# Parking a second extra expert half in the residual buffer, and rebuilding the scaled residual later from the normalised rows

A Trainium2 kernel in raw Bass, reviewed for correctness before it was run.

## The reference

~~~python
import numpy as np
import jax, jax.numpy as jnp
from jax import lax
D_MODEL = 2048
BATCH = 1
SEQ = 256
DEPTH = 1
CHUNK = 64
D_MIX = D_MODEL
D_A = D_MIX // 2
D_B = D_MIX // 4
D_C = D_MIX - D_A - D_B
CONV_A = 3
GMLP_BLOCK = 128
HEADS_B = 4
HEAD_DIM_B = D_B // HEADS_B
CONV_C = 31
D_IN = 3 * D_A + 2 * D_B + 2 * D_C
N_EXPERTS = 32
N_GROUPS = 8
EXPERTS_PER_GROUP = N_EXPERTS // N_GROUPS
TOP_K = 2
D_EXPERT = D_MODEL // 4
MOE_BLOCK = 256
LN_EPS = 1e-5
DEEPNORM_ALPHA = (2 * DEPTH) ** 0.25
DEEPNORM_BETA = (8 * DEPTH) ** -0.25
kernel_name = "hybrid_conv_gmlp_conformer_grouped_moe_deepnorm"
def layer_norm(x, g, b):
    xf = x.astype(jnp.float32)
    mu = jnp.mean(xf, axis=-1, keepdims=True)
    var = jnp.mean(jnp.square(xf - mu), axis=-1, keepdims=True)
    y = (xf - mu) * lax.rsqrt(var + LN_EPS) * g.astype(jnp.float32) + b.astype(jnp.float32)
    return y.astype(x.dtype)
def causal_dwconv(x, w):
    k, c = w.shape
    return lax.conv_general_dilated(
        x, w[:, None, :].astype(x.dtype), window_strides=(1,), padding=[(k - 1, 0)],
        dimension_numbers=("NWC", "WIO", "NWC"), feature_group_count=c)
def spatial_mask(dtype):
    pos = np.arange(GMLP_BLOCK) // CHUNK
    return jnp.asarray(pos[None, :] <= pos[:, None], dtype=dtype)
def hybrid_mixer(x, w_in, conv_a, gate_ws, gate_bs, ln_v_g, ln_v_b,
                 conv_c, conv_c_b, ln_c_g, ln_c_b, w_out):
    bsz, seq, _ = x.shape
    h = jnp.einsum("bsd,de->bse", x, w_in)
    cuts = [int(c) for c in np.cumsum([D_A, D_A, D_A, D_B, D_B, D_C])]
    b_gate, c_gate, xa, u, v, ca, cg = jnp.split(h, cuts, axis=-1)
    y_a = b_gate * causal_dwconv(c_gate * xa, conv_a)
    vn = layer_norm(v, ln_v_g, ln_v_b)
    vb = vn.reshape(bsz, seq // GMLP_BLOCK, GMLP_BLOCK, HEADS_B, HEAD_DIM_B)
    ws = gate_ws * spatial_mask(gate_ws.dtype)[None]
    z = jnp.einsum("hij,bnjhd->bnihd", ws, vb) + gate_bs.T[None, None, :, :, None]
    y_b = u * z.reshape(bsz, seq, D_B)
    glu = ca * jax.nn.sigmoid(cg)
    y_c = causal_dwconv(glu, conv_c) + conv_c_b
    y_c = jax.nn.silu(layer_norm(y_c, ln_c_g, ln_c_b))
    y = jnp.concatenate([y_a, y_b, y_c], axis=-1)
    return jnp.einsum("bse,ed->bsd", y, w_out)
def grouped_moe(x, w_router, b_router, w1, w3, w2):
    bsz, seq, d = x.shape
    xt = x.reshape(-1, d)
    t = xt.shape[0]
    s = jax.nn.sigmoid(jnp.einsum("td,de->te", xt.astype(jnp.float32),
                                  w_router.astype(jnp.float32)))
    sel = (s + b_router.astype(jnp.float32)).reshape(t, N_GROUPS, EXPERTS_PER_GROUP)
    group_score = lax.top_k(sel, TOP_K)[0].sum(-1)
    g_idx = jnp.argmax(group_score, axis=-1)
    cand = jnp.take_along_axis(sel, g_idx[:, None, None], axis=1)[:, 0]
    _, local = lax.top_k(cand, TOP_K)
    e_idx = g_idx[:, None] * EXPERTS_PER_GROUP + local
    s_sel = jnp.take_along_axis(s, e_idx, axis=1)
    gates = s_sel / jnp.sum(s_sel, axis=-1, keepdims=True)
    m = t * TOP_K
    flat_e = e_idx.reshape(m)
    flat_t = jnp.arange(m, dtype=jnp.int32) // TOP_K
    flat_g = gates.reshape(m)
    order = jnp.argsort(flat_e)
    se = flat_e[order]
    counts = jnp.bincount(flat_e, length=N_EXPERTS)
    padded = (counts + MOE_BLOCK - 1) // MOE_BLOCK * MOE_BLOCK
    pend = jnp.cumsum(padded)
    pstart = pend - padded
    start = jnp.cumsum(counts) - counts
    dest = pstart[se] + jnp.arange(m) - start[se]
    n_blocks = -(-m // MOE_BLOCK) + N_EXPERTS
    p = n_blocks * MOE_BLOCK
    slot_t = jnp.full((p,), t, jnp.int32).at[dest].set(flat_t[order])
    slot_g = jnp.zeros((p,), jnp.float32).at[dest].set(flat_g[order])
    blk_e = jnp.minimum(jnp.searchsorted(pend, jnp.arange(n_blocks) * MOE_BLOCK, side="right"),
                        N_EXPERTS - 1)
    x_pad = jnp.concatenate([xt, jnp.zeros((1, d), xt.dtype)], axis=0)
    def expert_block(args):
        tok, e = args
        xb = x_pad[tok]
        hb = jax.nn.silu(xb @ w1[e]) * (xb @ w3[e])
        return hb @ w2[e]
    y_slots = lax.map(expert_block, (slot_t.reshape(n_blocks, MOE_BLOCK), blk_e))
    y_slots = y_slots.reshape(p, d) * slot_g[:, None].astype(y_slots.dtype)
    y = jax.ops.segment_sum(y_slots, slot_t, num_segments=t + 1)[:t]
    return y.reshape(bsz, seq, d)
def setup_inputs(seed: int = 0) -> dict:
    key = jax.random.key(seed)
    ks = jax.random.split(key, 24)
    L, D, E, F = DEPTH, D_MODEL, N_EXPERTS, D_EXPERT
    nrm = lambda k, shape, scale: jax.random.normal(k, shape, jnp.float32) * scale
    return {
        "x": nrm(ks[0], (BATCH, SEQ, D), 1.0),
        "ln_in_g": 1.0 + nrm(ks[1], (D,), 0.02),
        "ln_in_b": nrm(ks[2], (D,), 0.02),
        "w_in": nrm(ks[3], (L, D, D_IN), D ** -0.5),
        "conv_a": nrm(ks[4], (L, CONV_A, D_A), CONV_A ** -0.5),
        "gate_ws": nrm(ks[5], (L, HEADS_B, GMLP_BLOCK, GMLP_BLOCK), GMLP_BLOCK ** -0.5),
        "gate_bs": 1.0 + nrm(ks[6], (L, HEADS_B, GMLP_BLOCK), 0.1),
        "ln_v_g": 1.0 + nrm(ks[7], (L, D_B), 0.02),
        "ln_v_b": nrm(ks[8], (L, D_B), 0.02),
        "conv_c": nrm(ks[9], (L, CONV_C, D_C), CONV_C ** -0.5),
        "conv_c_b": nrm(ks[10], (L, D_C), 0.02),
        "ln_c_g": 1.0 + nrm(ks[11], (L, D_C), 0.02),
        "ln_c_b": nrm(ks[12], (L, D_C), 0.02),
        "w_out": nrm(ks[13], (L, D_MIX, D), DEEPNORM_BETA * D_MIX ** -0.5),
        "ln1_g": 1.0 + nrm(ks[14], (L, D), 0.02),
        "ln1_b": nrm(ks[15], (L, D), 0.02),
        "w_router": nrm(ks[16], (D, E), D ** -0.5),
        "b_router": nrm(ks[17], (E,), 0.01),
        "w1": nrm(ks[18], (L, E, D, F), D ** -0.5),
        "w3": nrm(ks[19], (L, E, D, F), D ** -0.5),
        "w2": nrm(ks[20], (L, E, F, D), DEEPNORM_BETA * F ** -0.5),
        "ln2_g": 1.0 + nrm(ks[21], (L, D), 0.02),
        "ln2_b": nrm(ks[22], (L, D), 0.02),
    }
def reference(x, ln_in_g, ln_in_b, w_in, conv_a, gate_ws, gate_bs, ln_v_g, ln_v_b,
              conv_c, conv_c_b, ln_c_g, ln_c_b, w_out, ln1_g, ln1_b,
              w_router, b_router, w1, w3, w2, ln2_g, ln2_b):
    h = layer_norm(x, ln_in_g, ln_in_b)
    for l in range(DEPTH):
        mix = hybrid_mixer(h, w_in[l], conv_a[l], gate_ws[l], gate_bs[l], ln_v_g[l], ln_v_b[l],
                           conv_c[l], conv_c_b[l], ln_c_g[l], ln_c_b[l], w_out[l])
        h = layer_norm(DEEPNORM_ALPHA * h + mix, ln1_g[l], ln1_b[l])
        ffn = grouped_moe(h, w_router, b_router, w1[l], w3[l], w2[l])
        h = layer_norm(DEEPNORM_ALPHA * h + ffn, ln2_g[l], ln2_b[l])
    return h
_drawn_inputs = setup_inputs
def setup_inputs(seed=0):
    import zlib
    import numpy as np
    out = dict(_drawn_inputs(seed))
    spreads = {}
    factors = {'ln_v_g': 8.0,
     'ln_v_b': 14.447,
     'conv_c_b': 3.38,
     'ln_c_g': 13.762,
     'ln_c_b': 8.0,
     'ln2_g': 7.641,
     'ln2_b': 7.818}
    for name, (base, spread) in spreads.items():
        noise = np.random.default_rng([zlib.crc32(name.encode()), seed]).standard_normal(out[name].shape)
        drawn = base * np.exp(spread * noise) if base else spread * noise
        out[name] = __import__('jax').numpy.asarray(drawn.astype(out[name].dtype))
    for name, factor in factors.items():
        out[name] = (out[name] * factor).astype(out[name].dtype)
    return out
~~~

## The kernel before

This version passed the check below.

Parts that the change does not touch are left out, as marked.

~~~python
from contextlib import ExitStack
import concourse.bass as bass
from concourse import mybir
P = 128
F32 = mybir.dt.float32
F32R = mybir.dt.float32r
I32 = mybir.dt.int32
ALU = mybir.AluOpType
ACT = mybir.ActivationFunctionType
AX_X = mybir.AxisListType.X
EPS = 1e-5
ALPHA = 2.0 ** 0.25
FAR = 1e30
def hybrid_layer(nc, x, ln_in_g, ln_in_b, w_in, conv_a, gate_ws, gate_bs, ln_v_g, ln_v_b,
                 conv_c, conv_c_b, ln_c_g, ln_c_b, w_out, ln1_g, ln1_b, w_router, b_router,
                 w1, w3, w2, ln2_g, ln2_b, out):
    _, SEQ, D = x.shape
    TT = SEQ // P
    KT = D // P
    TAPS_A, D_A = conv_a.shape[1:]
    TAPS_C, D_C = conv_c.shape[1:]
    HEADS = gate_ws.shape[1]
    BLK = gate_ws.shape[2]
    D_B = ln_v_g.shape[1]
    E = w_router.shape[1]
    FE = w1.shape[3]
    FT = FE // P
    CW = 512
    CT = CW // P
    NG, GE = 8, 4
    CAP = 64
    BLOCKS = SEQ // CAP
    PAIRS = E // 2
    NC = D // CW
    N_IN = w_in.shape[2] // CW
    N_OUT = NC
    N_MIX = N_IN + N_OUT
    STEP_UNITS = 12
    SLOTS = 8
    TWO = 2
    HALF = KT // 2
    SPLIT_FILLS = 32
    EXTRA = SLOTS
    ROW_A = TAPS_C + 3
    ROWS = ROW_A + 2 * TAPS_A
    PAD_A, PAD_C = TAPS_A - 1, TAPS_C - 1
    assert TT == 2 and BLK == P and D_A == 2 * CW and D_B == D_C == CW and HEADS == CT
    assert TWO * STEP_UNITS % SLOTS == 0 and PAIRS % TWO == 0
    UNIT = 4
    UNITS = KT // UNIT
    U_LEN = UNIT * CW
    UNIT_FLOATS = 2 * U_LEN
    assert UNIT_FLOATS == HALF * CW == TT * D
    N_UNITS = N_MIX * UNITS
    SPLITS = 3
    PRODUCTS = ((0, 0), (0, 1), (1, 0))
    GROUPS = KT // 4
# ... lines 58 to 63 left out
    N_FIRST = 4
    assert len(in_cols) == N_IN
    with ExitStack() as ctx:
        def sb(name, shape, dt=F32):
            return ctx.enter_context(nc.sbuf_tensor(name, shape, dt))
        def sem(name):
            return ctx.enter_context(nc.semaphore(name))
# ... lines 71 to 82 left out
        psum = ctx.enter_context(nc.psum_tensor("psum", [P, 8, CW], F32))
# ... lines 84 to 109 left out
                             (1, P)):
            smalls.append(slot0[:, at:at + parts * width].rearrange("p (c s) -> p c s", c=parts))
            at += parts * width
        assert at <= UNIT_FLOATS
        glu, gated_x, rows_all, chan, ws_raw, ws_t, ln_all = smalls
        ln_rows = ln_all[0:2 * KT, 0, :]
        rows = rows_all[0:ROWS, 0, :]
        ln_chan = sb("ln_chan", [P, 4, KT])
        gain = sb("gain", [P, 2, KT])
        scale1 = sb("scale1", [P, TT])
        ident = sb("ident", [P, P])
        ones = sb("ones", [P, P])
        mean_w = sb("mean_w", [P, P])
        before = sb("before", [P, P])
        slot_no = sb("slot_no", [P, 2 * TT, CAP])
        group_key = sb("group_key", [P, TT, NG])
        table_scratch = sb("table_scratch", [P, 2])
        fold = sb("fold", [P, E])
        b_rt = sb("b_rt", [P, E])
# ... lines 129 to 160 left out
        s_x = [sem(f"x_loaded{t}") for t in range(TT)]
        s_small, s_ws, s_g, s_vrow, s_out = (
            sem(n) for n in ("rows_loaded", "ws_loaded", "ln_rows_loaded", "v_rows_loaded", "stored"))
        raw_loaded = [sem(f"raw_unit_loaded{i}") for i in range(UNITS)]
        s_ln, ln_turned, ln_chan_ready = sem("ln_rows_loaded_small"), sem("ln_rows_turned"), sem("ln_chan_ready")
        h_cm_ready = [sem(f"h_channel_major_ready{i}") for i in range(2)]
        in_low_pool = sem("in_low_pool_ready")
        loaded = [sem(f"expert_half_loaded{i}") for i in range(SLOTS)]
        second_rows = [sem(f"late_second_quarters_loaded{i}") for i in range(3)]
        extra_loaded = sem("extra_half_loaded")
        loaded_again = [sem(f"expert_half_loaded_again{i}") for i in range(SLOTS)]
        s_wide, s_third, s_tail = ([sem(f"last_{name}_columns_loaded{f}") for f in range(FT)]
                                   for name in ("wide", "third", "fourth"))
        high_ready, low_ready = sem("high_ready"), sem("low_ready")
        in_high, in_low = sem("in_high_ready"), sem("in_low_ready")
        consts = sem("consts_ready")
        units_done = sem("units_done")
        experts_done = sem("expert_units_done")
        drained = [sem(f"psum_drained{i}") for i in range(3)]
# ... lines 180 to 199 left out
        y_high_ready, gates_done = sem("y_high_ready"), sem("token_gates_ready")
        gather_ready, gather_drained = sem("gather_ready"), sem("gather_drained")
        silu_ready, hidden_ready = sem("silu_ready"), sem("hidden_ready")
        ht_ready, ht_drained = sem("hidden_t_ready"), sem("hidden_t_drained")
        gt_ready, gt_drained = sem("onehot_t_ready"), sem("onehot_t_drained")
        y_ready, y_drained = sem("y_ready"), sem("y_drained")
        comb_ready, comb_added = sem("combined_ready"), sem("combined_added")
        y_out, first_added = sem("y_out"), sem("last_combined_first_tile_added")
        def slot_of(m):
            assert m != EXTRA
            return m if m < EXTRA else (m - 1) % SLOTS
        LATE = STEP_UNITS * PAIRS - SLOTS - 2
        def arrivals(m):
            return 16 * sum(2 if i < SPLIT_FILLS else 1
                            for i in range(m + 1) if i != EXTRA and slot_of(i) == slot_of(m))
        SPREAD_BANKS = (6, 4, 6, 0)
        def quarter_of(m, r):
            if m == EXTRA:
                return (flat_d[:, 0:D], area_c[:].rearrange("p k s -> p (k s)")[:, KT * P:KT * P + D])[r]
            return slots[slot_of(m)][:, r * D:(r + 1) * D]
        def chunk_psum(n):
            b = 2 * (n % 3)
            return psum[:, b:b + 2, :]
        def channel_psum(n):
            return chunk_psum(n).rearrange("p b (c s) -> p (b c) s", s=SEQ)
        def spread(row):
            return row.partition_broadcast(P)
# ... lines 227 to 233 left out
        def _(sp):
            for t in range(TT):
                sp.dma_start(area_a[:, t, :], x[0, t * P:(t + 1) * P, :]).then_inc(s_x[t], 16)
                if t == 0:
                    for r, src in enumerate((ln_in_g, ln_in_b)):
# ... lines 239 to 254 left out
                for r, src in enumerate((ln1_g[0], ln1_b[0])):
                    sp.dma_start(gain[:, r, :].rearrange("p (h k) -> p h k", h=2),
                                 src.rearrange("(h p k) -> p h k", h=2, p=P)).then_inc(s_gain, 16)
                sp.wait_ge(w_sums_ready, 1)
                for r, src in enumerate((ln1_g[0], ln1_b[0])):
                    sp.dma_start(rows_1[r * NC:(r + 1) * NC, :],
                                 src.rearrange("(c w) -> c w", w=CW)).then_inc(s_rows, 16)
            def load_quarter(m, r):
                sp.dma_start(quarter_of(m, r), half_matrix(m % STEP_UNITS, m // STEP_UNITS)[:, r * D:(r + 1) * D]).then_inc(
                    extra_loaded if m == EXTRA else loaded[slot_of(m)], 16)
            ahead = {UNITS * N_IN + 4 + i: at for i, at in enumerate(((2, 0), (2, 1), (7, 1), (0, 0), (0, 1), (1, 0), (1, 1)))}
            for u in range(N_UNITS):
                n, q = divmod(u, UNITS)
                if n < N_IN:
                    src = w_in[0][:, in_cols[n]:in_cols[n] + CW]
                else:
                    src = w_out[0][:, (n - N_IN) * CW:(n - N_IN + 1) * CW]
                if u >= UNITS:
                    sp.wait_ge(units_done, u - UNITS + 1)
# ... lines 274 to 289 left out
            def load_expert_unit(m, j, pair):
                sp.dma_start(slots[slot_of(m)], half_matrix(j, pair)).then_inc(loaded[slot_of(m)], 16)
            def load_again(n, j, pair):
                sp.dma_start(slots[n % SLOTS], half_matrix(j, pair)).then_inc(loaded_again[n % SLOTS], 16)
            def last_unit_used(j):
                sp.wait_ge(experts_done, (STEP_UNITS - 1) * (PAIRS - 2) + 2 * UNITS + j // 2 * 2 + 2)
            def unit_used(it, j, r=1):
                if j < STEP_UNITS - 2 or r == 0:
                    sp.wait_ge(experts_done, (STEP_UNITS - 1) * it + j // 2 * 2 + r + 1)
                else:
                    sp.wait_ge(y_ready, NC * it + NC)
            for freed, quarters in ((UNITS - 3, ((3, 0),)), (UNITS - 2, ((3, 1), (6, 0), (6, 1))),
                                    (UNITS - 1, ((4, 0), (5, 0))), (UNITS, ((4, 1), (5, 1), (7, 0), (EXTRA, 0), (EXTRA, 1)))):
                sp.wait_ge(units_done, N_UNITS - UNITS + freed)
                for m, r in quarters:
                    load_quarter(m, r)
            N_HALVES = PAIRS * STEP_UNITS
            refills = [((m, m + 1), m - EXTRA - 1) for m in range(EXTRA + 1, EXTRA + SLOTS, 2)]
            refills += [((EXTRA + SLOTS + 1,), EXTRA + 1)]
            refills += [((m, m + 1), m - SLOTS) for m in range(EXTRA + SLOTS + 2, SPLIT_FILLS, 2)]
            for both, held in refills:
                for r in range(2):
                    unit_used(held // STEP_UNITS, held % STEP_UNITS, r)
                    for m in both:
                        load_quarter(m, r)
            LAST = N_HALVES - 2 * SLOTS
            for m in range(SPLIT_FILLS, LAST):
                unit_used((m - SLOTS) // STEP_UNITS, (m - SLOTS) % STEP_UNITS)
                load_expert_unit(m, m % STEP_UNITS, m // STEP_UNITS)
# ... lines 319 to 328 left out
            for j in range(0, SLOTS // 2, 2):
                last_unit_used(j)
                load_pair(LAST + SLOTS + j, SLOTS + j, PAIRS - 2)
            def load_columns(m, at, i, f, first, end, signal):
                rows_of = w2[0, E - 2 + i].rearrange("(h p r) d -> h p r d", h=2, p=P)[f // 2][:, f % 2]
                width = (end - first) * CW
                sp.dma_start(slots[slot_of(m)][:, at * width:(at + 1) * width], rows_of[:, first * CW:end * CW]).then_inc(signal, 16)
            last_unit_used(SLOTS - 4)
            for f in range(FT):
# ... lines 338 to 364 left out
            for t in range(TT):
                for h in range(2):
                    sp.wait_ge(y_out, 2 * t + h + 1)
                    cols = slice(h * D // 2, (h + 1) * D // 2)
                    sp.dma_start(out[0, t * P:(t + 1) * P, cols], area_b[:, t, cols]).then_inc(s_out, 16)
            sp.wait_ge(s_out, 16 * 2 * TT)
        @block.gpsimd
        def _(pool):
# ... lines 373 to 387 left out
            def input_low(k):
                pool.wait_ge(in_high, TT * k + 1)
                tiles = slice(4 * k, 4 * k + 4)
                nc.gpsimd.tensor_tensor(in_part[1][:, tiles, 0:P], area_d[:, tiles, 0:P],
                                        in_part[0][:, tiles, 0:P].bitcast(F32), ALU.subtract).then_inc(in_low_pool, 1)
            input_low(0)
            for k in range(1, GROUPS):
                input_low(k)
            pool.wait_ge(s_rows, 16 * 2)
            nc.gpsimd.tensor_scalar(rows_1, rows_1, ALPHA, None, ALU.mult).then_inc(rows_scaled, 1)
        CONSTS = 9
        @block.tensor
        def _(pe):
# ... lines 401 to 407 left out
                        mm = pe.transpose(psum[:, 4 * t + g, j * P:(j + 1) * P],
                                          area_b[:, t, k * P:(k + 1) * P], ident[:])
                    mm.then_inc(extra_ready, 1)
            pe.wait_ge(s_ln, 16 * 2)
            pe.transpose(psum[:, 7, 0:2 * KT], ln_rows, ident[0:2 * KT, 0:2 * KT]).then_inc(ln_turned, 1)
            def keep_clock(n, bank):
                for _ in range(n):
                    pe.matmul(psum[:, bank, 0:2 * TT * CAP], ones[:], slot_no[:].rearrange("p t s -> p (t s)"),
                              start=True, stop=True)
            keep_clock(5, 4)
            turn_rows(normed, 0)
            pe.wait_ge(ln_chan_ready, 1)
            turn_rows(normed, 1)
            pe.wait_ge(h_cm_ready[0], 1)
            keep_clock(4, 0)
            def unit(u):
                pe.wait_ge(high_ready, u + 1)
                pe.wait_ge(low_ready, u + 1)
                return w_high[u % SPLITS], w_low[u % UNITS]
            def channels(n, after=()):
                after = dict(after)
                if n >= 3:
                    pe.wait_ge(drained[n % 3], n // 3)
                o = channel_psum(n)
# ... lines 432 to 447 left out
            def tokens(n, after=()):
# ... lines 449 to 452 left out
                for q in range(UNITS):
                    w = unit(UNITS * n + q)
                    if n == N_IN:
                        pe.wait_ge(in_high, TT * KT // 4 + (1 if q == 0 else UNITS))
                        pe.wait_ge(in_low, GROUPS + (1 if q == 0 else UNITS))
                    by_tile = n >= N_IN and q == UNITS - 1
                    order = [(k, t) for k in range(UNIT) for t in range(TT)]
# ... lines 460 to 547 left out
                    pe.wait_ge(r_kept, TT * (NC - 1) + t + 1)
                    for k in range(KT - CT, KT):
                        mm = pe.matmul(psum[:, 5, t * E:(t + 1) * E], area_d[:, k, t * P:(t + 1) * P],
                                       w_scaled[:, k, :], start=False, stop=k == KT - 1, skip_group_check=True)
                mm.then_inc(logits_ready, 1)
            def spread_rows(c):
                b = SPREAD_BANKS[c]
                if c == 0:
                    pe.wait_ge(rows_scaled, 1)
                elif c == 1:
                    pe.wait_ge(logits_fixed, 1)
                elif c == 2:
                    pe.wait_ge(x1_ready, 1)
                for r in range(2):
                    one_row = ident[:, r * NC + c:r * NC + c + 1].to_broadcast([P, P])
                    mm = pe.matmul(psum[:, b + r, :], one_row, router_w[:, 0:CW], start=True, stop=True)
                mm.then_inc(rows_spread, 1)
            tokens(N_IN)
            tokens(N_IN + 1, {1: [(turn_sums, 0)]})
            tokens(N_IN + 2, {1: [(turn_sums, 1)], 2: [(logits_part, 0)]})
            tokens(N_IN + 3, {0: [(logits_part, 1)], 1: [(turn_sums, 2)], 2: [(logits_part, 2)]})
            turn_sums(3)
            logits_rest()
            spread_rows(0)
            spread_rows(1)
            pe.wait_ge(picks_ready, 1)
            picks = rt[:, 5, :]
            pe.matmul(psum[:, 1, 0:2 * E], before[:], picks, start=True, stop=False, skip_group_check=True)
            pe.matmul(psum[:, 1, 2 * E:3 * E], ones[:], picks[:, 0:E], start=False, stop=False, skip_group_check=True)
            pe.matmul(psum[:, 1, E:3 * E], ones[:], picks, start=False, stop=True,
                      skip_group_check=True).then_inc(ranks_ready, 1)
            def gather(it, b, g):
                for j in range(4):
                    for t in range(TT):
                        mm = pe.matmul(psum[:, 2 + g % 2, j * P:(j + 1) * P],
                                       area_b[:, t, (4 * g + j) * P:(4 * g + j + 1) * P],
                                       one_hot[:, b, t, :], start=t == 0, stop=t == TT - 1)
                mm.then_inc(gather_ready, 1)
            def arrived(m):
                pair = (m // 2 * 2, m // 2 * 2 + 1)
                if m % 2 == 0:
                    for n in pair:
                        if n == EXTRA:
                            pe.wait_ge(extra_loaded, 16 * 2)
                        else:
                            pe.wait_ge(loaded[slot_of(n)], arrivals(n))
                elif LATE <= m < LATE + 6:
                    pe.wait_ge(second_rows[(m - LATE) // 2], 16 * 2)
                return [[quarter_of(n, r) for r in range(2)] for n in pair]
            def arrived_again(i2, n):
                fills = TWO * STEP_UNITS // SLOTS
                pair = (n // 2 * 2, n // 2 * 2 + 1)
                if n % 2 == 0:
                    for one in pair:
                        pe.wait_ge(loaded_again[one % SLOTS], 16 * fills * (i2 - PAIRS // TWO) + 16 * (one // SLOTS + 1))
                return [[slots[one % SLOTS][:, r * D:(r + 1) * D] for r in range(2)] for one in pair]
            def combine(it, c):
                if c == 0:
                    pe.wait_ge(gt_drained, it + 1)
                    pe.wait_ge(y_drained, NC * it + 2)
                else:
                    pe.wait_ge(y_drained, NC * it + c + 1)
                    pe.wait_ge(comb_added, NC * it + c)
                for t in range(TT):
# ... lines 612 to 614 left out
            def combine_apart(it, c):
                if c == 0:
                    pe.wait_ge(gt_drained, PAIRS)
                    pe.wait_ge(ht_drained, PAIRS)
                pe.wait_ge(y_drained, NC * it + c + 1)
                pe.wait_ge(comb_added, NC * it + c - 1)
                turned = one_hot_t_2 if it == PAIRS - 1 else one_hot_t
# ... lines 622 to 624 left out
                    mm = pe.matmul(psum[:, bank, :], turned[:, t, :], y_low[:, c % 2, :], start=False, stop=True)
                mm.then_inc(comb_ready, 1)
            def slot_gates(it, b):
                pe.wait_ge(gather_drained, 4 * it + 2)
                pe.wait_ge(gates_done, 1)
                for t in range(TT):
                    mm = pe.matmul(psum[:, 3, 0:2], one_hot[:, b, t, :], gate[:, t, bass.ds(2 * it, 2)],
                                   start=t == 0, stop=t == TT - 1)
                mm.then_inc(slot_gates_ready, 1)
            def unit_products(it, s, halves_of, behind, first=False):
                for j in range(2 * UNITS):
                    if j < UNITS:
                        pe.wait_ge(gather_drained, 4 * it + j + 1)
                    w = [half[j % 2].rearrange("p (k f) -> p k f", f=CW) for half in halves_of(j)]
                    for k in range(UNIT):
                        kk = UNIT * (j % UNITS) + k
                        for i in range(2):
                            mm = pe.matmul(psum[i * CAP:(i + 1) * CAP, j // UNITS, :],
                                           gathered[:, kk, i * CAP:(i + 1) * CAP], w[i][:, k, :],
                                           start=kk == 0, stop=kk == KT - 1)
                    mm.then_inc(experts_done, 1)
                    if j == 1:
                        if not first:
                            pe.wait_ge(gt_drained, it)
                        slot_gates(it, s)
                        if first:
                            pe.wait_ge(normed_late, 2 * TT)
                        gather(it, s, 2)
                    if j == (2 if first else 1):
                        pe.wait_ge(slot_gates_kept, it + 1)
                        gather(it, s, 3)
                        if first:
                            spread_rows(2)
                    if behind and 2 <= j < 2 + NC:
                        combine(it - 1, j - 2)
            def gather_ahead(it, s):
                pe.wait_ge(onehot_ready, it + 2)
                gather(it + 1, 1 - s, 0)
                gather(it + 1, 1 - s, 1)
            def turn_hidden(it, s):
                pe.wait_ge(hidden_ready, it + 1)
                for f in range(FT):
# ... lines 667 to 671 left out
            def hidden_rows(f, halves):
# ... lines 673 to 675 left out
                        mm = pe.matmul(psum[i * CAP:(i + 1) * CAP, 4 + c, :],
                                       hidden_t[:, f, i * CAP:(i + 1) * CAP], w[i][:, c, :],
                                       start=f == 0, stop=f == FT - 1)
                    if f == FT - 1:
                        mm.then_inc(y_ready, 1)
                if f < FT - 1:
                    mm.then_inc(experts_done, 1)
            def step(it, first=False):
                s = it % TWO
                unit_products(it, s, lambda j: arrived(STEP_UNITS * it + j), not first, first)
                gather_ahead(it, s)
                turn_hidden(it, s)
                pe.wait_ge(ht_drained, it + 1)
                if first:
                    pe.wait_ge(x1_ready, NC - 1)
                else:
                    pe.wait_ge(comb_added, NC * it)
                for f in range(FT):
                    hidden_rows(f, arrived(STEP_UNITS * it + 2 * UNITS + f))
                    if first and f == 1:
                        pe.wait_ge(gt_drained, 1)
                        spread_rows(NC - 1)
                if first:
                    pe.wait_ge(x1_ready, NC)
            def step_again(i2, s):
                it = TWO * i2 + s
                pe.wait_ge(comb_added, NC * it)
                unit_products(it, s, lambda j: arrived_again(i2, STEP_UNITS * s + j), False)
                gather_ahead(it, s)
                turn_hidden(it, s)
                pe.wait_ge(ht_drained, it + 1)
                for f in range(FT):
                    hidden_rows(f, arrived_again(i2, STEP_UNITS * s + 2 * UNITS + f))
                for c in range(NC):
                    combine(it, c)
            def last_rows(f, c, halves, signal):
# ... lines 712 to 717 left out
                elif c == 0:
                    mm.then_inc(experts_done, 1)
            def last_two_steps():
                a, b = PAIRS - 2, PAIRS - 1
# ... lines 722 to 736 left out
                for f in range(FT):
                    for c in range(2):
                        if f == 0:
                            pe.wait_ge(y_drained, NC * b + c - 3)
                        last_rows(f, c, [wide[i][:, f, c, :] for i in range(2)], s_wide)
                    if f < 2:
                        combine_apart(a, 2 + f)
                for f in range(FT):
                    if f == 0:
                        pe.wait_ge(y_drained, NC * b)
                    if f == FT - 1:
                        combine_apart(b, 0)
# ... lines 749 to 755 left out
            for g in range(2):
                pe.wait_ge(normed, 2 * TT + TT * (g + 1))
                gather(0, 0, g)
            for it in range(PAIRS - 2):
# ... lines 760 to 763 left out
            with pe.If(more > 0):
                pe.wait_ge(onehot_ready, PAIRS + 1)
                pe.wait_ge(ht_drained, PAIRS)
                pe.wait_ge(gt_drained, PAIRS)
                pe.wait_ge(comb_added, NC * PAIRS)
                gather(PAIRS, 0, 0)
# ... lines 770 to 777 left out
        def _(act):
            def root(n, t):
                act.wait_ge(var_ready, n)
                act.activation(rstd[:, t, 1], rstd[:, t, 0], ACT.Sqrt).then_inc(root_ready, 1)
            def normalise_tile(t):
                act.wait_ge(scale_ready, t + 1)
                for h in range(2):
                    cols = slice(h * D // 2, (h + 1) * D // 2)
                    act.activation(area_b[:, t, cols], area_a[:, t, cols], ACT.Identity,
                                   scale=rstd[:, t, 2:3], bias=rstd[:, t, 3:4]).then_inc(normed, 1)
            def normalise_group(g):
                for t in range(TT):
                    dst, src = group_of(g, t)
                    act.activation(dst, src, ACT.Identity,
                                   scale=rstd[:, t, 2:3], bias=rstd[:, t, 3:4]).then_inc(normed, 1)
            def bring_table(n, function):
                act.activation(table_scratch[:, n:n + 1], ones[:, 0:1], function)
# ... lines 795 to 991 left out
        def _(dve):
# ... lines 993 to 1150 left out
            def residual(n):
                cols = slice((n - N_IN) * CW, (n - N_IN + 1) * CW)
                for t in range(TT):
# ... lines 1154 to 1157 left out
                    v.scalar_tensor_tensor(out=area_a[:, t, cols], in0=area_b[:, t, cols], scalar=ALPHA,
                                           in1=chunk_psum(n)[:, t, :], op0=ALU.mult, op1=ALU.add).then_inc(
                                               first_sums if t == 0 else drained[n % 3], 1)
                    if t == 0:
# ... lines 1162 to 1243 left out
            dve.wait_ge(scale_ready, TT * 2)
            def t2(ap):
                return ap.rearrange("p (t e) -> p t e", t=TT)
            def g4(ap):
                return ap.rearrange("p (g e) -> p g e", e=GE)
            probs, sel, picks, wins, small = (rt[:, n, :] for n in (0, 1, 5, 6, 7))
# ... lines 1250 to 1253 left out
                                            op0=ALU.mult, op1=ALU.add))
            dve.wait_ge(logits_ready, 1)
            for t in range(TT):
                ins = v.scalar_tensor_tensor(out=small[:, t * E:(t + 1) * E], in0=psum[:, 5, t * E:(t + 1) * E],
                                             scalar=rstd[:, t, 2:3], in1=logit_bias[:, t * E:(t + 1) * E],
                                             op0=ALU.mult, op1=ALU.add)
                if t < TT - 1:
                    link(ins)
            ins.then_inc(logits_fixed, 1)
            link(v.tensor_scalar(scale1[:], rstd[:, :, 2], 1.0, None, ALU.mult))
            dve.wait_ge(probs_ready, 1)
            dve.wait_ge(s_brt, 16)
            link(v.tensor_tensor(t2(sel), t2(probs), b_rt[:].unsqueeze(1).to_broadcast([P, TT, E]), ALU.add))
            s4 = g4(sel)
            beats = rt_2[:, 2 * TT * E:5 * TT * E].rearrange("p (g e j) -> p g e j", e=GE, j=GE - 1)
            NGT = TT * NG
            for e in range(GE):
                if e < GE - 1:
                    v.tensor_tensor(beats[:, :, e, e:], s4[:, :, e:e + 1].to_broadcast([P, NGT, GE - 1 - e]),
# ... lines 1273 to 1302 left out
            for g in range(UNITS // 2, UNITS):
                for t in range(TT):
                    dst, src = group_of(g, t)
                    v.tensor_scalar(dst, src, rstd[:, t, 2:3], rstd[:, t, 3:4], ALU.mult, ALU.add).then_inc(
                        normed_late, 1)
            dve.wait_ge(normed_late, 2 * TT)
            link(v.tensor_reduce(best[:, 0:1], psum[:, 1, 2 * E:3 * E], AX_X, ALU.max))
            link(v.tensor_tensor(small, probs, picks, ALU.mult))
            v.tensor_scalar(overflow[:], best[:, 0:1], float(CAP), None, ALU.is_gt).then_inc(flag_ready, 1)
            dve.wait_ge(flag_ready, 1)
            link(v.tensor_reduce(best, t2(small), AX_X, ALU.add))
            link(v.reciprocal(best, best))
            for b in range(BLOCKS + 1):
                ins = v.tensor_tensor(gate[:, :, b * E:(b + 1) * E], t2(small),
                                      best.unsqueeze(2).to_broadcast([P, TT, E]), ALU.mult)
            ins.then_inc(gates_done, 1)
            for b in range(1, BLOCKS + 1):
                link(v.tensor_scalar(rank[:, :, b * E:(b + 1) * E], rank[:, :, 0:E], -1.0 * CAP * b, None, ALU.add))
            def place_ahead(it, s, behind):
                if behind:
                    dve.wait_ge(gt_ready, it)
                place(it + 1, 1 - s)
            def hide(it, last=False):
                dve.wait_ge(silu_ready, it + 1)
                dve.wait_ge(slot_gates_kept, it + 1)
                if last:
                    dve.wait_ge(experts_done, (STEP_UNITS - 1) * (it - 1) + 4 * UNITS)
                else:
                    dve.wait_ge(experts_done, (STEP_UNITS - 1) * it + 2 * UNITS)
                for h in range(2):
                    cols = slice(h * CW // 2, (h + 1) * CW // 2)
                    ins = v.scalar_tensor_tensor(out=hidden[:, cols].rearrange("p (r n) -> p n r", r=2),
# ... lines 1335 to 1337 left out
                                                 op0=ALU.mult, op1=ALU.mult)
                ins.then_inc(hidden_ready, 1)
            def keep_y_low(it, c):
                dve.wait_ge(y_high_ready, NC * it + c + 1)
                v.tensor_tensor(y_low[:, c % 2, :], psum[:, 4 + c, :], y_high[:, c % 2, :].bitcast(F32),
                                ALU.subtract).then_inc(y_drained, 1)
            def add_combined(it, c, at, done=False):
                dve.wait_ge(comb_ready, NC * it + c + 1)
                cols = slice(c * CW, (c + 1) * CW)
                v.tensor_tensor(area_a[:, 0, cols], area_a[:, 0, cols], psum[:, at, :], ALU.add)
                v.tensor_tensor(area_a[:, 1, cols], area_a[:, 1, cols], psum[:, at + 1, :],
                                ALU.add).then_inc(comb_added, 1)
                if done:
                    dve.wait_ge(comb_added, NC * it + c + 1)
                    v.bn_stats(stats[:, 0, c, :], area_a[:, 0, cols])
                    v.bn_stats(stats[:, 1, c, :], area_a[:, 1, cols]).then_inc(stats_done, 1)
            def add_last(c):
                dve.wait_ge(comb_ready, NC * (PAIRS - 1) + c + 1)
                cols = slice(c * CW, (c + 1) * CW)
                for t in range(TT):
                    v.tensor_tensor(area_a[:, t, cols], area_a[:, t, cols], psum[:, 2 * (c % 2) + t, :],
                                    ALU.add).then_inc(comb_added if t == TT - 1 else first_added, 1)
                dve.wait_ge(first_added, c + 1)
                v.bn_stats(stats[:, 0, c, :], area_a[:, 0, cols])
                dve.wait_ge(comb_added, NC * (PAIRS - 1) + c + 1)
                v.bn_stats(stats[:, 1, c, :], area_a[:, 1, cols]).then_inc(stats_done, 1)
            def lows_and_adds(it, done):
                keep_y_low(it, 0)
                keep_y_low(it, 1)
                add_combined(it, 0, 4, done)
                keep_y_low(it, 2)
                add_combined(it, 1, 4, done)
                keep_y_low(it, 3)
                add_combined(it, 2, 4, done)
                add_combined(it, 3, 4, done)
            def scaled_x1(c):
                dve.wait_ge(rows_spread, c + 1)
                if c < NC // 2:
                    dve.wait_ge(normed, 2 * TT + UNITS // 2 * TT)
                cols = slice(c * CW, (c + 1) * CW)
                b = SPREAD_BANKS[c]
                for t in range(TT):
                    ins = v.scalar_tensor_tensor(out=area_a[:, t, cols], in0=area_a[:, t, cols], scalar=mv[:, t, 0:1],
                                                 in1=psum[:, b, :], op0=ALU.subtract, op1=ALU.mult)
                link(ins)
                for t in range(TT):
                    ins = v.scalar_tensor_tensor(out=area_a[:, t, cols], in0=area_a[:, t, cols],
                                                 scalar=scale1[:, t:t + 1], in1=psum[:, b + 1, :],
                                                 op0=ALU.mult, op1=ALU.add)
                ins.then_inc(x1_ready, 1)
            for it in range(PAIRS):
                if it < PAIRS - 1:
                    place_ahead(it, it % 2, it > 0)
                if it == 0:
                    for c in range(NC - 1):
                        scaled_x1(c)
                if 0 < it < PAIRS - 1:
                    lows_and_adds(it - 1, False)
                hide(it, it == PAIRS - 1)
                if it == 0:
                    scaled_x1(NC - 1)
                    dve.wait_ge(x1_ready, NC)
            keep_y_low(PAIRS - 2, 0)
            keep_y_low(PAIRS - 2, 1)
            for c in range(NC):
                add_combined(PAIRS - 2, c, 2 * (c % 2))
                if c + 2 < NC:
                    keep_y_low(PAIRS - 2, c + 2)
            more = dve.value_load(overflow[0:1, 0:1], min_val=0, max_val=1)
            keep_y_low(PAIRS - 1, 0)
            keep_y_low(PAIRS - 1, 1)
# ... lines 1409 to 1434 left out
            for m in range(2 * TT):
# ... lines 1436 to 1442 left out
                v.scalar_tensor_tensor(out=area_b[:, t, cols], in0=area_b[:, t, cols], scalar=rstd[:, t, 2:3],
                                       in1=ln2_shift[:, cols], op0=ALU.mult, op1=ALU.add).then_inc(y_out, 1)
_INS = ["x", "ln_in_g", "ln_in_b", "w_in", "conv_a", "gate_ws", "gate_bs", "ln_v_g", "ln_v_b", "conv_c",
        "conv_c_b", "ln_c_g", "ln_c_b", "w_out", "ln1_g", "ln1_b", "w_router", "b_router", "w1", "w3", "w2",
        "ln2_g", "ln2_b"]
def kernel(**inputs):
# ... lines 1449 to 1454 left out
    for name in _INS:
        a = _np.ascontiguousarray(inputs[name])
        arrays[f"in_{name}_dram"] = a
        args.append(nc.dram_tensor(f"in_{name}_dram", a.shape, _mybir.dt.from_np(a.dtype), kind="ExternalInput").ap())
    shape = inputs["x"].shape
    args.append(nc.dram_tensor("out_0_dram", shape, _mybir.dt.float32, kind="ExternalOutput").ap())
# ... lines 1461 to 1464 left out
~~~

## The change

The change lets one more expert half matrix (number 9) load before the expert steps begin. It goes into `area_a`, which is free once the layer-norm groups have been written to `area_b`. The residual `x1` is then rebuilt from the normalised rows in `area_b`, times the ALPHA-scaled gain row and plus the ALPHA-scaled shift row. Chunks 0 and 1 are rebuilt late in step 0 and chunks 2 and 3 during step 1. The row broadcasts move out of the router phase into PSUM banks that are idle at those points, `scale1` disappears, and the slot ring becomes aligned to pairs.

~~~diff
--- before.py
+++ after.py
@@ -115,9 +115,8 @@
         ln_rows = ln_all[0:2 * KT, 0, :]
         rows = rows_all[0:ROWS, 0, :]
         ln_chan = sb("ln_chan", [P, 4, KT])
         gain = sb("gain", [P, 2, KT])
-        scale1 = sb("scale1", [P, TT])
         ident = sb("ident", [P, P])
         ones = sb("ones", [P, P])
         mean_w = sb("mean_w", [P, P])
         before = sb("before", [P, P])
@@ -166,9 +165,9 @@
         h_cm_ready = [sem(f"h_channel_major_ready{i}") for i in range(2)]
         in_low_pool = sem("in_low_pool_ready")
         loaded = [sem(f"expert_half_loaded{i}") for i in range(SLOTS)]
         second_rows = [sem(f"late_second_quarters_loaded{i}") for i in range(3)]
-        extra_loaded = sem("extra_half_loaded")
+        extra_loaded = [sem(f"extra_half_loaded{i}") for i in range(2)]
         loaded_again = [sem(f"expert_half_loaded_again{i}") for i in range(SLOTS)]
         s_wide, s_third, s_tail = ([sem(f"last_{name}_columns_loaded{f}") for f in range(FT)]
                                    for name in ("wide", "third", "fourth"))
         high_ready, low_ready = sem("high_ready"), sem("low_ready")
@@ -205,16 +204,18 @@
         y_ready, y_drained = sem("y_ready"), sem("y_drained")
         comb_ready, comb_added = sem("combined_ready"), sem("combined_added")
         y_out, first_added = sem("y_out"), sem("last_combined_first_tile_added")
         def slot_of(m):
-            assert m != EXTRA
-            return m if m < EXTRA else (m - 1) % SLOTS
+            assert m not in (EXTRA, EXTRA + 1)
+            return m if m < EXTRA else (m - 2) % SLOTS
         LATE = STEP_UNITS * PAIRS - SLOTS - 2
         def arrivals(m):
             return 16 * sum(2 if i < SPLIT_FILLS else 1
-                            for i in range(m + 1) if i != EXTRA and slot_of(i) == slot_of(m))
-        SPREAD_BANKS = (6, 4, 6, 0)
+                            for i in range(m + 1) if i not in (EXTRA, EXTRA + 1) and slot_of(i) == slot_of(m))
+        SPREAD_BANKS = (0, 2, 6, 6)
         def quarter_of(m, r):
+            if m == EXTRA + 1:
+                return flat_a[:, r * D:(r + 1) * D]
             if m == EXTRA:
                 return (flat_d[:, 0:D], area_c[:].rearrange("p k s -> p (k s)")[:, KT * P:KT * P + D])[r]
             return slots[slot_of(m)][:, r * D:(r + 1) * D]
         def chunk_psum(n):
@@ -260,9 +261,9 @@
                     sp.dma_start(rows_1[r * NC:(r + 1) * NC, :],
                                  src.rearrange("(c w) -> c w", w=CW)).then_inc(s_rows, 16)
             def load_quarter(m, r):
                 sp.dma_start(quarter_of(m, r), half_matrix(m % STEP_UNITS, m // STEP_UNITS)[:, r * D:(r + 1) * D]).then_inc(
-                    extra_loaded if m == EXTRA else loaded[slot_of(m)], 16)
+                    extra_loaded[m - EXTRA] if m in (EXTRA, EXTRA + 1) else loaded[slot_of(m)], 16)
             ahead = {UNITS * N_IN + 4 + i: at for i, at in enumerate(((2, 0), (2, 1), (7, 1), (0, 0), (0, 1), (1, 0), (1, 1)))}
             for u in range(N_UNITS):
                 n, q = divmod(u, UNITS)
                 if n < N_IN:
@@ -302,12 +303,15 @@
                                     (UNITS - 1, ((4, 0), (5, 0))), (UNITS, ((4, 1), (5, 1), (7, 0), (EXTRA, 0), (EXTRA, 1)))):
                 sp.wait_ge(units_done, N_UNITS - UNITS + freed)
                 for m, r in quarters:
                     load_quarter(m, r)
+            sp.wait_ge(normed, 2 * TT + UNITS // 2 * TT)
+            sp.wait_ge(normed_late, 2 * TT)
+            for r in range(2):
+                load_quarter(EXTRA + 1, r)
             N_HALVES = PAIRS * STEP_UNITS
-            refills = [((m, m + 1), m - EXTRA - 1) for m in range(EXTRA + 1, EXTRA + SLOTS, 2)]
-            refills += [((EXTRA + SLOTS + 1,), EXTRA + 1)]
-            refills += [((m, m + 1), m - SLOTS) for m in range(EXTRA + SLOTS + 2, SPLIT_FILLS, 2)]
+            refills = [((m, m + 1), m - EXTRA - 2 if m < EXTRA + 2 + SLOTS else m - SLOTS)
+                       for m in range(EXTRA + 2, SPLIT_FILLS, 2)]
             for both, held in refills:
                 for r in range(2):
                     unit_used(held // STEP_UNITS, held % STEP_UNITS, r)
                     for m in both:
@@ -413,14 +417,11 @@
             def keep_clock(n, bank):
                 for _ in range(n):
                     pe.matmul(psum[:, bank, 0:2 * TT * CAP], ones[:], slot_no[:].rearrange("p t s -> p (t s)"),
                               start=True, stop=True)
-            keep_clock(5, 4)
             turn_rows(normed, 0)
             pe.wait_ge(ln_chan_ready, 1)
             turn_rows(normed, 1)
-            pe.wait_ge(h_cm_ready[0], 1)
-            keep_clock(4, 0)
             def unit(u):
                 pe.wait_ge(high_ready, u + 1)
                 pe.wait_ge(low_ready, u + 1)
                 return w_high[u % SPLITS], w_low[u % UNITS]
@@ -553,12 +554,15 @@
             def spread_rows(c):
                 b = SPREAD_BANKS[c]
                 if c == 0:
                     pe.wait_ge(rows_scaled, 1)
+                    pe.wait_ge(gt_drained, 1)
                 elif c == 1:
-                    pe.wait_ge(logits_fixed, 1)
+                    pe.wait_ge(gather_drained, 4 + UNITS // 2)
                 elif c == 2:
-                    pe.wait_ge(x1_ready, 1)
+                    pe.wait_ge(y_drained, NC)
+                else:
+                    pe.wait_ge(x1_ready, NC - 1)
                 for r in range(2):
                     one_row = ident[:, r * NC + c:r * NC + c + 1].to_broadcast([P, P])
                     mm = pe.matmul(psum[:, b + r, :], one_row, router_w[:, 0:CW], start=True, stop=True)
                 mm.then_inc(rows_spread, 1)
@@ -567,10 +571,10 @@
             tokens(N_IN + 2, {1: [(turn_sums, 1)], 2: [(logits_part, 0)]})
             tokens(N_IN + 3, {0: [(logits_part, 1)], 1: [(turn_sums, 2)], 2: [(logits_part, 2)]})
             turn_sums(3)
             logits_rest()
-            spread_rows(0)
-            spread_rows(1)
+            pe.wait_ge(logits_fixed, 1)
+            keep_clock(7, 4)
             pe.wait_ge(picks_ready, 1)
             picks = rt[:, 5, :]
             pe.matmul(psum[:, 1, 0:2 * E], before[:], picks, start=True, stop=False, skip_group_check=True)
             pe.matmul(psum[:, 1, 2 * E:3 * E], ones[:], picks[:, 0:E], start=False, stop=False, skip_group_check=True)
@@ -586,10 +590,10 @@
             def arrived(m):
                 pair = (m // 2 * 2, m // 2 * 2 + 1)
                 if m % 2 == 0:
                     for n in pair:
-                        if n == EXTRA:
-                            pe.wait_ge(extra_loaded, 16 * 2)
+                        if n in (EXTRA, EXTRA + 1):
+                            pe.wait_ge(extra_loaded[n - EXTRA], 16 * 2)
                         else:
                             pe.wait_ge(loaded[slot_of(n)], arrivals(n))
                 elif LATE <= m < LATE + 6:
                     pe.wait_ge(second_rows[(m - LATE) // 2], 16 * 2)
@@ -630,9 +634,9 @@
                 for t in range(TT):
                     mm = pe.matmul(psum[:, 3, 0:2], one_hot[:, b, t, :], gate[:, t, bass.ds(2 * it, 2)],
                                    start=t == 0, stop=t == TT - 1)
                 mm.then_inc(slot_gates_ready, 1)
-            def unit_products(it, s, halves_of, behind, first=False):
+            def unit_products(it, s, halves_of, behind, first=False, second=False):
                 for j in range(2 * UNITS):
                     if j < UNITS:
                         pe.wait_ge(gather_drained, 4 * it + j + 1)
                     w = [half[j % 2].rearrange("p (k f) -> p k f", f=CW) for half in halves_of(j)]
@@ -648,14 +652,15 @@
                             pe.wait_ge(gt_drained, it)
                         slot_gates(it, s)
                         if first:
                             pe.wait_ge(normed_late, 2 * TT)
+                        if second:
+                            pe.wait_ge(x1_ready, 2)
                         gather(it, s, 2)
-                    if j == (2 if first else 1):
                         pe.wait_ge(slot_gates_kept, it + 1)
                         gather(it, s, 3)
-                        if first:
-                            spread_rows(2)
+                    if second and j in (4, 5):
+                        spread_rows(j - 2)
                     if behind and 2 <= j < 2 + NC:
                         combine(it - 1, j - 2)
             def gather_ahead(it, s):
                 pe.wait_ge(onehot_ready, it + 2)
@@ -681,23 +686,21 @@
                 if f < FT - 1:
                     mm.then_inc(experts_done, 1)
             def step(it, first=False):
                 s = it % TWO
-                unit_products(it, s, lambda j: arrived(STEP_UNITS * it + j), not first, first)
+                if it == 1:
+                    pe.wait_ge(x1_ready, 1)
+                unit_products(it, s, lambda j: arrived(STEP_UNITS * it + j), not first, first, it == 1)
                 gather_ahead(it, s)
                 turn_hidden(it, s)
                 pe.wait_ge(ht_drained, it + 1)
-                if first:
-                    pe.wait_ge(x1_ready, NC - 1)
-                else:
+                if not first:
                     pe.wait_ge(comb_added, NC * it)
                 for f in range(FT):
                     hidden_rows(f, arrived(STEP_UNITS * it + 2 * UNITS + f))
                     if first and f == 1:
-                        pe.wait_ge(gt_drained, 1)
-                        spread_rows(NC - 1)
-                if first:
-                    pe.wait_ge(x1_ready, NC)
+                        spread_rows(0)
+                        spread_rows(1)
             def step_again(i2, s):
                 it = TWO * i2 + s
                 pe.wait_ge(comb_added, NC * it)
                 unit_products(it, s, lambda j: arrived_again(i2, STEP_UNITS * s + j), False)
@@ -1259,9 +1262,8 @@
                                              op0=ALU.mult, op1=ALU.add)
                 if t < TT - 1:
                     link(ins)
             ins.then_inc(logits_fixed, 1)
-            link(v.tensor_scalar(scale1[:], rstd[:, :, 2], 1.0, None, ALU.mult))
             dve.wait_ge(probs_ready, 1)
             dve.wait_ge(s_brt, 16)
             link(v.tensor_tensor(t2(sel), t2(probs), b_rt[:].unsqueeze(1).to_broadcast([P, TT, E]), ALU.add))
             s4 = g4(sel)
@@ -1360,44 +1362,46 @@
                 dve.wait_ge(first_added, c + 1)
                 v.bn_stats(stats[:, 0, c, :], area_a[:, 0, cols])
                 dve.wait_ge(comb_added, NC * (PAIRS - 1) + c + 1)
                 v.bn_stats(stats[:, 1, c, :], area_a[:, 1, cols]).then_inc(stats_done, 1)
-            def lows_and_adds(it, done):
+            def lows_and_adds(it, done, first=False):
                 keep_y_low(it, 0)
                 keep_y_low(it, 1)
                 add_combined(it, 0, 4, done)
                 keep_y_low(it, 2)
                 add_combined(it, 1, 4, done)
                 keep_y_low(it, 3)
-                add_combined(it, 2, 4, done)
-                add_combined(it, 3, 4, done)
+                for c in range(2, NC):
+                    if first:
+                        scaled_x1(c)
+                    add_combined(it, c, 4, done)
             def scaled_x1(c):
                 dve.wait_ge(rows_spread, c + 1)
-                if c < NC // 2:
-                    dve.wait_ge(normed, 2 * TT + UNITS // 2 * TT)
-                cols = slice(c * CW, (c + 1) * CW)
+                half, part = divmod(c, 2)
+                def by_channel(ap):
+                    return ap.rearrange("p (s q) -> p s q", q=2 * UNIT)
                 b = SPREAD_BANKS[c]
-                for t in range(TT):
-                    ins = v.scalar_tensor_tensor(out=area_a[:, t, cols], in0=area_a[:, t, cols], scalar=mv[:, t, 0:1],
-                                                 in1=psum[:, b, :], op0=ALU.subtract, op1=ALU.mult)
+                outs = [by_channel(area_a[:, t, c * CW:(c + 1) * CW]) for t in range(TT)]
+                for t in range(TT):
+                    rows_of = area_b[:, t, half * D // 2:(half + 1) * D // 2].rearrange("p (q s) -> p s q", q=2 * UNIT)
+                    ins = v.tensor_tensor(outs[t], rows_of[:, part * CAP:(part + 1) * CAP], by_channel(psum[:, b, :]),
+                                          ALU.mult)
                 link(ins)
                 for t in range(TT):
-                    ins = v.scalar_tensor_tensor(out=area_a[:, t, cols], in0=area_a[:, t, cols],
-                                                 scalar=scale1[:, t:t + 1], in1=psum[:, b + 1, :],
-                                                 op0=ALU.mult, op1=ALU.add)
+                    ins = v.tensor_tensor(outs[t], outs[t], by_channel(psum[:, b + 1, :]), ALU.add)
                 ins.then_inc(x1_ready, 1)
+                dve.wait_ge(x1_ready, c + 1)
             for it in range(PAIRS):
                 if it < PAIRS - 1:
                     place_ahead(it, it % 2, it > 0)
-                if it == 0:
-                    for c in range(NC - 1):
-                        scaled_x1(c)
                 if 0 < it < PAIRS - 1:
-                    lows_and_adds(it - 1, False)
+                    lows_and_adds(it - 1, False, it == 1)
                 hide(it, it == PAIRS - 1)
                 if it == 0:
-                    scaled_x1(NC - 1)
-                    dve.wait_ge(x1_ready, NC)
+                    dve.wait_ge(normed, 2 * TT + UNITS // 2 * TT)
+                    dve.wait_ge(experts_done, 2 * UNITS + 2)
+                    scaled_x1(0)
+                    scaled_x1(1)
             keep_y_low(PAIRS - 2, 0)
             keep_y_low(PAIRS - 2, 1)
             for c in range(NC):
                 add_combined(PAIRS - 2, c, 2 * (c % 2))
~~~

## The check

The check is the build for the chip, then a run in the instruction-level simulator with its race detector on. The run must end, and the outputs must be finite and agree with the reference within bounds. The ways it can end:

A. it passes
B. a data race: two accesses to the same memory (SBUF, PSUM or DRAM) that nothing orders, a PSUM bank conflict among them
C. a semaphore race: a wait that different increments can meet, or an increment or clear that is not ordered with a wait and can change what the wait sees
D. deadlock or hang: instructions wait on each other for ever, whether the build finds the cycle, the simulator stops, or the run times out
E. NaN or inf turns up in an output or on the way
F. wrong values: finite, but they differ from the reference by more than the check allows
G. a read of memory that was never written or still holds another tile's data, or an access out of bounds
H. the build refuses the kernel: no space, an operand or instruction that the hardware rules do not allow, or a check of the builder such as low-precision accumulation
I. the chip stops the program with an error

## The review, before the run

**Slot ring.** `slot_of(m)` is now `(m - 2) % SLOTS` past half 9. Refills cover m = 10..31 once each. m = 10, 12, 14, 16 wait on halves 0, 2, 4, 6, and m = 18 waits on half 10, which shares slot 0. `arrivals(10)` is 64, which is two quarters of half 0 plus two of half 10. For m ≥ 32 the held half is still m − 8, so the tail arithmetic holds. Safe in the visible lines.

**Half 9 in `flat_a`.** SP waits `normed` ≥ 8 and `normed_late` ≥ 4, which are the full counts of the readers that fill `area_b`. The earlier transposes of the sums precede `logits_ready`, which DVE has already awaited. PE waits `extra_loaded[1]` ≥ 32. DVE overwrites `area_a` only after `experts_done` ≥ 2·4+2 = 10, which means rows f = 0 and f = 1 are done, so both quarters have been read. Safe.

**Layout of the rebuilt residual.** Channel half·1024 + s·8 + q sits in `area_b` at half·1024 + q·128 + s. Chunk c takes s from part·64 for 64 values, so every operand is [P, 64, 8]. ACT's groups are covered by the `normed` wait and DVE's own by `normed_late`. The algebra matches the old form.

**Banks 0 and 1, `spread_rows(0)`.** It waits `gt_drained` ≥ 1, and PE has already passed `hidden_ready` and `ht_drained`. Step 1's first product waits `x1_ready` ≥ 1. Safe.

**Banks 6 and 7, `spread_rows(2)` and `spread_rows(3)`.** They wait `y_drained` ≥ 4 and `x1_ready` ≥ 3. Combines use banks 4 and 5. Step 1's output rows wait `comb_added` ≥ 4, which DVE reaches after `scaled_x1(3)`. The interleave of keep, add and scale has no cycle. Safe.

**Banks 2 and 3, `spread_rows(1)`.** This is the place that deserves the least trust. On entry, `gather_drained` ≥ 6 means both gathers made ahead are drained. On exit, DVE's `scaled_x1(1)` reads `psum[:, 2, :]` for the gain and then `psum[:, 3, :]` for the shift, and signals `x1_ready` = 2.

PE's next writes there are in step 1 at j = 1. The order is `slot_gates(it, s)`, then `if second: pe.wait_ge(x1_ready, 2)`, then `gather(it, s, 2)`. But `slot_gates` itself writes `psum[:, 3, 0:2]`, and it runs before that wait.

What PE holds by then:
- `x1_ready` ≥ 1, which is only `scaled_x1(0)`.
- `gather_drained` ≥ 6, already true before the rows were spread.
- `gt_drained` ≥ 1 and `gates_done` ≥ 1, both older.
- `loaded` for halves 12 and 13, which follow from PE's own `experts_done`.

None of these follows DVE's add from bank 3. The old code ended step 0 with `pe.wait_ge(x1_ready, NC)`, which the change removes.

Sixteen product matmuls stand between the two accesses, so the values would probably come out right. Elapsed time is not an ordering, though, and the write overlaps the read in columns 0:2. The Trainium skill's PSUM page calls for a semaphore per bank and quadrant between TensorE and VectorE. The cure is to move the `x1_ready` ≥ 2 wait above `slot_gates`.

**Router phase.** `keep_clock(7, 4)` keeps the `logits_fixed` wait that the old bank 4 spread had, and nothing reads its result. Dropping `pe.wait_ge(h_cm_ready[0], 1)` together with the bank 0 warm-up relies on the waits inside `channels`, which are not shown. The old wait was tied to a write of bank 0 alone.

**Lifetimes not shown.** `router_w[:, 0:CW]`, which holds `rows_1`, must now survive into step 1. `flat_a` must exist with the dtype the expert matmul expects. Neither can be closed from the visible lines.

**Numerics.** Reusing the affine-normalised rows instead of subtracting the mean first changes only rounding.

Chances: A 0.14, B 0.74, C 0.02, D 0.03, E 0.01, F 0.02, G 0.02, H 0.02, I 0.00.

Forecast: B.

## The result

The version failed with a data race.

~~~text
PsumBankConflict: PSUM bank conflict (core 0): PE WRITE(psum) and the earlier DVE READ(psum) both use PSUM bank 3, partitions 0-31, and nothing orders them: the earlier instruction is DVE instruction #356 and engine PE is only synchronized with DVE instructions through #352. Two engines may not access one 2048-byte PSUM bank within the same 32-partition quadrant at the same time, reads included and whether or not their bytes overlap (here partitions 0-127 on DVE and 0-127 on PE): the bank is one single-ported RAM per partition and the hardware does not arbitrate. On trn2 the NEFF runs to completion and NRT reports TRAINIUM_NC_ERROR_TYPE_PSUM_COLLISION (NRT_EXEC_COMPLETED_WITH_ERR, code 1004), a colliding read can return corrupted data and a colliding Activation or DVE write is mostly dropped; measured for every pairing of a PE write, an Activation read or write and a DVE read or write in one block, clean across quadrants and across banks. Order the two with a semaphore wait, or put them on different banks. (neuron-cc's scheduler fences such pairs, in a pass concourse does not run; Tile serializes the accesses to each PSUM bank.)
Prior Instruction I-8516 : DVE TensorTensor out=[dt.float32@area_a_set+2560:[[4096, 128], [1, 512]]] in=[dt.float32@area_a_set+2560:[[4096, 128], [1, 512]], dt.float32@psum_set+1536:[[4096, 128], [1, 512]]] op=AluOpType.add  update:S[scaled_x1_ready]++1
Current Instruction I-3556 :  PE Matmult wait:S[token_gates_ready]>=1 out=[dt.float32@psum_set+1536:[[4096, 128], [1, 2]]] in=[dt.float32@gate_set+2:[[320, 128], [1, 2]], dt.float32@one_hot_set+256:[[512, 128], [1, 128]]] start_tensor_calc=True stop_tensor_calc=False tile_size=(128, 128) tile_position=(0, 0) 
~~~

## The repair

A later version passed the same check. Against the failing version:

~~~diff
--- before.py
+++ after.py
@@ -644,23 +644,23 @@
                         kk = UNIT * (j % UNITS) + k
                         for i in range(2):
                             mm = pe.matmul(psum[i * CAP:(i + 1) * CAP, j // UNITS, :],
                                            gathered[:, kk, i * CAP:(i + 1) * CAP], w[i][:, k, :],
                                            start=kk == 0, stop=kk == KT - 1)
                     mm.then_inc(experts_done, 1)
                     if j == 1:
                         if not first:
                             pe.wait_ge(gt_drained, it)
+                        if second:
+                            pe.wait_ge(x1_ready, 2)
                         slot_gates(it, s)
                         if first:
                             pe.wait_ge(normed_late, 2 * TT)
-                        if second:
-                            pe.wait_ge(x1_ready, 2)
                         gather(it, s, 2)
                         pe.wait_ge(slot_gates_kept, it + 1)
                         gather(it, s, 3)
                     if second and j in (4, 5):
                         spread_rows(j - 2)
                     if behind and 2 <= j < 2 + NC:
                         combine(it - 1, j - 2)
             def gather_ahead(it, s):
                 pe.wait_ge(onehot_ready, it + 2)
~~~

## Which parts matter

Each of these was run through the same check:

- only the part of the repair at lines 653 to 653 (from `slot_gates(it, s)`) of the failing version: passed the check
- only the part of the repair at lines 656 to 657 (from `if second:`) of the failing version: failed with a data race, as before

## Why

**The fault.** `SPREAD_BANKS = (0, 2, 6, 6)` puts the chunk 1 broadcast in PSUM banks 2 and 3: `spread_rows(1)` writes gain to bank 2 and shift to bank 3. In `scaled_x1(1)`, DVE reads bank 3 through `by_channel(psum[:, b + 1, :])` and then raises `x1_ready` to 2. Bank 3 also has another tenant: `slot_gates` writes `psum[:, 3, 0:2]`.

In `unit_products`, the failing version orders step 1 like this at j = 1:

- `slot_gates(it, s)`, which writes bank 3;
- `pe.wait_ge(x1_ready, 2)`, under `if second:`;
- `gather(it, s, 2)`, which writes bank 2.

The wait for DVE's last read of the broadcast comes one call too late. It guards the gathers but not the gate matmul.

**Reading the message.**

- The earlier access reads `psum_set+1536`. Since 1536 = 3·512, this is bank 3.
- Its output is `area_a_set+2560`, which is 2048 + 512: t = 1, chunk 1. It updates `scaled_x1_ready`. It is therefore the last add of `scaled_x1(1)`.
- The later access writes two columns at the same offset. It reads `gate_set+2`, and `bass.ds(2 * it, 2)` gives it = 1. It reads `one_hot_set+256`, which is b = 1, t = 0. It is the first matmul of `slot_gates(1, 1)`.
- DVE #356 is unordered and PE is synchronised only through #352. `scaled_x1` issues four vector instructions. This fits #352 as the last of `scaled_x1(0)`, reached through `pe.wait_ge(x1_ready, 1)` in `step`, and #353–356 as `scaled_x1(1)`.

The waits PE performs before that matmul do not help. `gather_drained` ≥ 6 had already been awaited by `spread_rows(1)` itself. `gt_drained` ≥ 1 had been awaited by `spread_rows(0)`. The wait on the matmul in the message, `token_gates_ready` ≥ 1, belongs to an event before the pair loop.

The version before was safe for two reasons. Its banks (6, 4, 6, 0) never put a broadcast in banks 2 or 3, and step 0 ended with `pe.wait_ge(x1_ready, NC)`. The change removed both.

**The repair.** Inserting `pe.wait_ge(x1_ready, 2)` before `slot_gates` is the cure. Run alone, that part passed. It orders the accesses and does not merely quiet the checker: `x1_ready` reaches 2 only when the last bank 3 read of `scaled_x1(1)` completes. The wait adds no cycle. `scaled_x1(1)` needs `rows_spread` ≥ 2 and `experts_done` ≥ 10, both raised by PE in step 0, earlier in PE's order.

Deleting the wait after `slot_gates` is tidying. That part alone failed with the same kind of race, and with the insertion in place the second wait is redundant.

**Not settled.** The race stopped the run, so nothing shows whether the failing version's values would have been right. Other remedies, such as making step 1's entry wait `x1_ready` ≥ 2, were not run.

## On a chip

Yes, if the two accesses meet in time: the Trainium skill's PSUM page says a TensorE write and a VectorE read in one bank and quadrant are not arbitrated, so the run ends with status 1004 and the colliding read can return wrong data. Whether they would meet here is not shown: no wait orders them, and the gap between them depends on how long PE's intervening product matmuls and load waits take.

## The review in hindsight

The review named the fault exactly and chose the right letter. The deciding step was opening up the helper that runs just before the wait: "But `slot_gates` itself writes `psum[:, 3, 0:2]`, and it runs before that wait." It then listed waits that PE had already passed and showed that none of them follows DVE's add. Its cure, moving the `x1_ready` ≥ 2 wait above `slot_gates`, is the repair that passed.

One remark was weaker than it sounds: "so the values would probably come out right". No durations were set beside it. The Trainium skill's VectorE page gives about 691 ns for an fp32 `tensor_tensor` of 512 elements in SBUF, so the four in `scaled_x1(1)` come to roughly 2.8 µs. Sixteen matmuls at the TensorE page's warm isolated gap of about 216 ns for 512 columns come to about 3.5 µs, though the dtype of these operands is not shown, and the pairs in separate column halves may overlap. The margin is not obviously wide.

On bank 3 in the old version the review mentions the removed `pe.wait_ge(x1_ready, NC)`, which is right. The old `SPREAD_BANKS = (6, 4, 6, 0)` adds that `spread_rows` did not write bank 3 before the change.

## What to carry to other kernels

When a change moves data into a different PSUM bank, list every instruction that writes or reads that bank, including small ones inside helper functions that use only a column or two. A wait protects only what the engine issues after it, so place it before the first new access to the bank, not before the largest one. When a broad wait is replaced by narrower ones, check each later access against the exact semaphore value reached by then. Work between two accesses on one engine does not order them with another engine.
